# A change to a kernel

A Trainium2 kernel in raw Bass. Each change is traced through the code before it is run; then its result is given, and at the end why.

## The inputs

From the reference program:

~~~python
D_MODEL = 1024
BATCH = 1
SEQ = 512
DEPTH = 1
GRID_W = 64
CTX_LEN = 256
GLA_HEADS = 4
GLA_DK = 64
GLA_DV = 128
GLA_WIDTH = GLA_HEADS * GLA_DV
GATE_RANK = 16
GATE_NORMALIZER = 16.0
CHUNK = 64
POOL_WINDOWS = (2, 4, 8, 16)
POOL_GROUP = 128
POOL_WIDTH = POOL_GROUP * len(POOL_WINDOWS)
MIX_WIDTH = GLA_WIDTH + POOL_WIDTH
Q_COLS = GLA_HEADS * GLA_DK
K_COLS = GLA_HEADS * GLA_DK
V_COLS = GLA_WIDTH
G_COLS = GLA_WIDTH
A_COLS = 2 * GATE_RANK
P_COLS = POOL_WIDTH
OFF_K = Q_COLS
OFF_V = OFF_K + K_COLS
OFF_G = OFF_V + V_COLS
OFF_A = OFF_G + G_COLS
OFF_P = OFF_A + A_COLS
IN_COLS = OFF_P + P_COLS
N_GROUPS = 4
EXPERTS_PER_GROUP = 8
N_EXPERTS = N_GROUPS * EXPERTS_PER_GROUP
TOP_K_INNER = 2
D_EXPERT = 256
EPS = 1e-6
DEPTH_2 = 2
N_A_LAYERS = DEPTH_2 // 2
N_B_LAYERS = DEPTH_2 - N_A_LAYERS
GDN_HEADS = 8
GDN_DK = 128
GDN_DV = 128
GDN_KDIM = GDN_HEADS * GDN_DK
GDN_VDIM = GDN_HEADS * GDN_DV
QKV_DIM = 2 * GDN_KDIM + GDN_VDIM
CONV_WIDTH = 4
SB_HEADS = 8
def setup_inputs(seed=0):
    out = dict(first_inputs(seed))
    for name, value in second_inputs(seed + 1).items():
        if name != "x":
            out[name + "_2"] = value
    return out
def setup_inputs(seed=0):
    import zlib
    import numpy as np
    out = dict(_drawn_inputs(seed))
    spreads = {}
    factors = {'attn_norm_2': 5.377,
     'ffn_norm_2': 5.193,
     'gdn_o_gain_2': 8.0,
     'kv_norm_2': 23.134,
     'k_gain_2': 22.888,
     'sb_q_gain_2': 26.708}
    for name, (base, spread) in spreads.items():
        noise = np.random.default_rng([zlib.crc32(name.encode()), seed]).standard_normal(out[name].shape)
        drawn = base * np.exp(spread * noise) if base else spread * noise
        out[name] = __import__('jax').numpy.asarray(drawn.astype(out[name].dtype))
    for name, factor in factors.items():
        out[name] = (out[name] * factor).astype(out[name].dtype)
    return out
~~~

## The kernel

This version passes the check below. Parts that the changes do not touch are left out, as marked.

~~~python
from contextlib import ExitStack
import numpy as np
import concourse.bass as bass
from concourse import mybir
F32 = mybir.dt.float32
U8 = mybir.dt.uint8
F32R = mybir.dt.float32r
ALU = mybir.AluOpType
ACT = mybir.ActivationFunctionType
AX = mybir.AxisListType
P = 128
D = 1024
# ... lines 13 to 18 left out
SLOTS = 8
NEXP = 32
FF = 2816
FT = FF // P
# ... lines 23 to 37 left out
        self.at, n = {}, 0
# ... lines 39 to 88 left out
    blocks, at = [], {}
# ... lines 90 to 103 left out
def program(nc, xT, ctxT, stream, experts, small, params, heads8, wdec, table, windows, outT):
    with ExitStack() as ctx:
# ... lines 106 to 141 left out
        block_in = [kept_sem(f"block_in{s}") for s in range(SLOTS)]
        blocks_done = kept_sem("blocks_done")
        issued = [0]
        def load_blocks(sp, upto_block):
            upto_block = min(upto_block, STREAM.n)
            def one(b, i=None):
# ... lines 148 to 156 left out
                sp.dma_start(ring[:, s, :], src).then_inc(block_in[s], 16)
# ... lines 158 to 160 left out
            turns = (upto_block - issued[0]) // SLOTS
            if turns > 1:
                with sp.Fori(0, turns) as i:
                    for j in range(SLOTS):
                        one(issued[0] + j, i)
                issued[0] += turns * SLOTS
# ... lines 167 to 169 left out
        def block_here(pe, b, later=None):
            v = 16 * (b // SLOTS + 1)
            pe.wait_ge(block_in[b % SLOTS], v if later is None else later * 16 + v)
# ... lines 173 to 181 left out
        def apart(eng):
            eng.wait_ge(small_in, 16)
# ... lines 184 to 288 left out
        wd_zero, wd_in, wa_rounded, wa_split, w_rounded, w_split = (
# ... lines 290 to 296 left out
        with nc.Block() as block:
# ... lines 298 to 306 left out
            def _(pool):
# ... lines 308 to 311 left out
                for n, b in enumerate(ORDER):
# ... lines 313 to 315 left out
                    pool.wait_ge(block_in[s], 16 * (b // SLOTS + 1))
                    if n == 1:
                        pool.wait_ge(h_split, KT)
                    for h in range(2):
                        c = slice(h * 512, (h + 1) * 512)
                        pool.tensor_copy(w_hi[:, n % 2, c], ring[:, s, c]).then_inc(w_rounded, 1)
                        pool.wait_ge(w_rounded, 2 * n + h + 1)
# ... lines 323 to 923 left out
        def fast_project_out(name, act_in, first_block, gate, next_block, meanwhile=None, places=None):
            with ExitStack() as st:
# ... lines 926 to 930 left out
                a_rounded, a_split, w_rounded, used, added = (
                    sem(f"{name}_{n}") for n in ("a_rounded", "a_split", "w_rounded", "used", "added"))
                with nc.Block() as block:
# ... lines 934 to 950 left out
                    def _(act):
                        def round_block(n):
                            b = first_block + n
                            act.wait_ge(block_in[b % SLOTS], 16 * (b // SLOTS + 1))
                            if n >= 2:
                                act.wait_ge(used, n - 1)
                            act.activation(w_hi[:, n % 2, :], ring[:, b % SLOTS, :], ACT.Copy).then_inc(w_rounded, 1)
# ... lines 958 to 963 left out
                    def _(ve):
                        def rest_of_block(n):
                            ve.wait_ge(w_rounded, n + 1)
# ... lines 967 to 1020 left out
        one = sb("one", [P, 8, TT, 1], on=moe)
# ... lines 1022 to 1047 left out
        (o_a_rounded, o_a_split, o_w_rounded, o_used, o_added) = (
            sem(f"o_{n}") for n in ("a_rounded", "a_split", "w_rounded", "used", "added"))
# ... lines 1050 to 1085 left out
        with nc.Block() as block:
            def quads(eng):
                return eng.value_load(meta[0:1, TILES_MAX:TILES_MAX + 1], min_val=HALF // 2, max_val=PAIRS // 2)
            @block.sync
            def _(sp):
# ... lines 1091 to 1147 left out
                with sp.Fori(2, later) as i:
# ... lines 1149 to 1167 left out
            def _(pe):
# ... lines 1169 to 1311 left out
                with pe.Fori(2, quads(pe)) as i:
                    two_pairs(i, later_heavy, later_down)
            @block.scalar
            def _(act):
                def round_block(n):
                    b = BO + n
                    act.wait_ge(block_in[b % SLOTS], 16 * (b // SLOTS + 1))
# ... lines 1319 to 1358 left out
                with act.Fori(0, quads(act)) as i:
# ... lines 1360 to 1373 left out
            def _(pool):
# ... lines 1375 to 1410 left out
                turns = quads(pool)
# ... lines 1412 to 1416 left out
                with pool.Fori(0, turns) as i:
# ... lines 1418 to 1434 left out
            def _(ve):
# ... lines 1436 to 1513 left out
                key, place, base, less, over_, more, upto_, beyond_by = (ex_[:, n, :] for n in range(8))
# ... lines 1515 to 1523 left out
                step(ve.tensor_reduce(place.unsqueeze(2), before_, AX.X, ALU.add))
                assert n[0] == PLACED, n[0]
                step(ve.tensor_scalar(less, place, HALF - 0.5, float(LIGHT - HEAVY), ALU.is_ge, ALU.mult))
                step(ve.tensor_scalar(base, place, HALF - 0.5, float(HEAVY - P * HALF), ALU.is_ge, ALU.mult))
                step(ve.scalar_tensor_tensor(base, place, float(P), base, ALU.mult, ALU.add))
# ... lines 1529 to 1579 left out
                step(ve.tensor_tensor(place_of_, names_.unsqueeze(2).to_broadcast([1, NEXP, NEXP]),
                                      place[0:1, :].unsqueeze(1).to_broadcast([1, NEXP, NEXP]), ALU.is_equal))
# ... lines 1582 to 1593 left out
                with ve.Fori(0, quads(ve)) as i:
# ... lines 1595 to 1644 left out
        relay, h_rounded, h_split, w_rounded, w_split = (
# ... lines 1646 to 1657 left out
        with nc.Block() as block:
# ... lines 1659 to 1661 left out
            def turns(eng, one_turn, last):
                one_turn(0, None, False)
                with eng.Fori(0, HEADS // 2 - 2) as i:
# ... lines 1665 to 1672 left out
            def _(pe):
# ... lines 1674 to 1766 left out
                turns(pe, one_turn, lambda before: [sums(u, before) for u in range(2)])
            @block.gpsimd
            def _(pool):
                def rest_of_block(t, n):
                    pool.wait_ge(w_rounded, t * 8 + n + 1)
# ... lines 1772 to 1783 left out
                with pool.Fori(0, HEADS // 2 - 1) as i:
# ... lines 1785 to 1787 left out
            def _(act):
                def round_block(t, n):
                    s = (BG + n) % SLOTS
                    act.wait_ge(block_in[s], t * 16 + 16 * ((BG + n) // SLOTS + 1))
                    act.activation(g_w[:, n % 4, :], ring[:, s, :], ACT.Copy).then_inc(w_rounded, 1)
# ... lines 1793 to 1872 left out
                turns(act, one_turn, lambda before: None)
            @block.vector
            def _(ve):
# ... lines 1876 to 1967 left out
                turns(ve, one_turn, last_means)
# ... lines 1969 to 2298 left out
        eps_set, n_sum, n_root, n_inv, a_done, w_rounded, used, added = (
            sem(f"on_{n}") for n in ("eps_set", "sum", "root", "inv", "a_done", "w_rounded", "used", "added"))
# ... lines 2301 to 2331 left out
        def feed_forward(layer, came_used, came):
# ... lines 2333 to 2336 left out
            names = ("x_ready", "x_formed", "x_rounded", "x_split", "squared", "added_up", "summed", "root",
                     "formed", "w_rounded", "w_split", "product", "p_copied", "v_made", "u_made", "g_made",
                     "g_scaled", "silu", "u_scaled", "act_ready", "a_rounded", "a_split", "row_done", "last_row",
                     "added")
            (x_ready, x_formed, x_rounded, x_split, squared, added_up, summed, root,
             formed, w_rounded, w_split, product, p_copied, v_made, u_made, g_made,
             g_scaled, silu_done, u_scaled, act_ready, a_rounded, a_split, row_done, last_row,
             added) = (sem(f"ff_{n}{layer}") for n in names)
            TURN = 4
            turns = (FT - 2) // TURN
            A11, A21S, S2, S3, A12, S4, A22 = range(7)
# ... lines 2348 to 2350 left out
            def at(count, i, each):
                return count if i is None else i * (TURN * each) + count
# ... lines 2353 to 2369 left out
            def tensor(pe):
                def times(p, o, i=None):
# ... lines 2372 to 2390 left out
                    m.then_inc(product, 1)
# ... lines 2392 to 2397 left out
                with pe.Fori(0, turns) as i:
                    for q in range(TURN):
# ... lines 2400 to 2418 left out
            def round_down(act, f):
                b = B1 + f
                act.wait_ge(block_in[b % SLOTS], 16 * (b // SLOTS + 1))
                if f < 2:
                    act.wait_ge(product, 7 * (FT - 1) + 2 * f + 2)
                else:
                    act.wait_ge(row_done, f - 1)
                act.activation(d_w[:, f % 2, 0, :], ring[:, b % SLOTS, :], ACT.Copy).then_inc(w_rounded, 1)
            def rest_of_down(ve, f):
                ve.wait_ge(w_rounded, 7 * FT + f + 1)
                ve.tensor_tensor(d_w[:, f % 2, 1, :], ring[:, (B1 + f) % SLOTS, :], d_w[:, f % 2, 0, :].bitcast(F32),
                                 ALU.subtract).then_inc(blocks_done, 1)
            def round_row(act, f):
                if f >= 2:
                    act.wait_ge(row_done, f - 1)
                else:
                    act.wait_ge(product, 7 * (FT - 1) + S4 + 1)
# ... lines 2436 to 2451 left out
                if k < 4:
                    act.activation(x_hi(0)[:, k, :], res[:, k, 0:HT], ACT.Copy, scale=gain).then_inc(x_rounded, 1)
            def square_tile(act, k):
                if k >= 4:
                    act.wait_ge(added_up, k - 3)
                act.activation(sg[:, k and 1 + (k - 1) % 3, :], res[:, k, :], ACT.Square).then_inc(squared, 1)
            def scalar_beside(act, n):
                scale_tile(act, n)
                square_tile(act, n)
            def round_w(act, n, o, i=None):
                if o == A11:
                    act.wait_ge(block_in[block(n, 0, i)[0]], block(n, 0, i)[1])
                if o in (A21S, S2, S3, S4):
                    act.wait_ge(formed, at(4 * n + (A21S, S2, S3, S4).index(o) + 1, i, 4))
                if o in (A11, A12, A22) and n:
                    act.wait_ge(product, at(7 * (n - 1) + o + 1, i, 7))
                src = {A11: weights(n, 0, 0), A12: weights(n, 0, 1), A22: weights(n, 1, 1)}.get(o)
                act.activation(w_of(o, 0), raw_w(o) if src is None else src, ACT.Copy
                               ).then_inc(w_rounded, 1)
            def copy_first(act, p, i=None):
                act.wait_ge(product, at(7 * p + 1, i, 7))
                act.activation(p1, out_of(p, 0), ACT.Copy).then_inc(p_copied, 1)
            def gate(act, p, i=None):
                act.wait_ge(g_scaled, at(2 * p + 2, i, 2))
                act.activation(sg[:, p % 4, :], sg[:, p % 4, :], ACT.Silu).then_inc(silu_done, 1)
            def scalar(act):
                def round_x(o, formed_, part=slice(0, 4)):
                    act.wait_ge(x_formed, formed_)
                    act.activation(x_hi(o)[:, part, :], x_of(o)[:, part, :], ACT.Copy
                                   ).then_inc(x_rounded, 1)
                def one_pair(p, i=None):
                    copy_first(act, p, i)
                    for o in range(5):
                        round_w(act, p + 1, o, i)
                    gate(act, p, i)
                    for o in range(5, 7):
                        round_w(act, p + 1, o, i)
                for o in range(4):
                    round_w(act, 0, o)
                round_x(1, 1)
                scalar_beside(act, KT - 2)
                round_x(2, 2, slice(0, 3))
                scale_tile(act, KT - 1)
                round_x(2, 5, slice(3, 4))
                act.wait_ge(came_used, KT)
                round_w(act, 0, 4)
                square_tile(act, KT - 1)
                round_x(3, 7)
                copy_first(act, 0)
                round_w(act, 0, 5)
                round_x(4, 7)
                round_w(act, 0, 6)
                round_x(5, 7)
                act.wait_ge(root, 1)
                act.activation(rs[:, :], rs[:, :], ACT.Sqrt).then_inc(root, 1)
                round_x(6, 7)
                for o in range(5):
                    round_w(act, 1, o)
                gate(act, 0)
                for o in range(5, 7):
                    round_w(act, 1, o)
                with act.Fori(0, turns) as i:
                    for q in range(TURN):
                        one_pair(1 + q, i)
                copy_first(act, FT - 1)
                for f in range(2):
                    round_down(act, f)
                for f in range(2):
                    round_row(act, f)
                gate(act, FT - 1)
                for f in range(1, FT):
                    if f >= 2:
                        round_row(act, f)
                    if f + 1 < FT and f + 1 >= 2:
                        round_down(act, f + 1)
            def gpsimd(pool):
                pool.wait_ge(squared, 1)
                for k in range(1, KT):
                    pool.wait_ge(squared, k + 1)
                    if k > 1:
# ... lines 2532 to 2569 stand in the diff
                    m.then_inc(blocks_done, 2)
                else:
                    m.then_inc(w_split, 1)
            def vector_beside(ve, n):
                if n == 4:
                    ve.wait_ge(x_ready, 4)
                    form_x(ve, 1, 3, 0, slice(0, 4))
                    rest_of_x(ve, 0, 4)
                if n == KT - 3:
                    s, v = block(0, 0, None)
                    ve.wait_ge(block_in[s], v)
                    for o in (A21S, S2, S3):
                        form(ve, 0, o)
                    for o in (A11, A21S, S3):
                        rest_of_w(ve, 0, o)
                if n == KT - 2:
                    ve.wait_ge(x_ready, KT - 1)
                    ve.wait_ge(x_formed, 1)
                    form_x(ve, 2, 5, 1, slice(0, 3))
                    form_x(ve, 3, 5, 3, slice(0, 3))
                    ve.wait_ge(x_formed, 2)
                    form_x(ve, 6, 4, 2, slice(0, 3))
                    rest_of_x(ve, 1, 5, slice(0, 3))
                    rest_of_x(ve, 2, 6, slice(0, 3))
            def vector(ve, beside=None):
                def row_of(p, i, a, b):
                    return act_[:, p, a:b] if i is None else flat(act_[:, bass.ds(i * TURN + p, 1), a:b])
                def first_sums(p, i=None):
                    ve.wait_ge(p_copied, at(p + 1, i, 1))
                    ve.wait_ge(product, at(7 * p + 3, i, 7))
                    ve.tensor_tensor(q_sum, p1, out_of(p, 2), ALU.add).then_inc(v_made, 1)
                    ve.wait_ge(v_made, at(2 * p + 1, i, 2))
                    ve.tensor_tensor(w_sum, q_sum, out_of(p, 1), ALU.add).then_inc(v_made, 1)
                def up_late(p, i=None):
                    ve.wait_ge(v_made, at(2 * p + 2, i, 2))
                    ve.wait_ge(product, at(7 * p + 4, i, 7))
                    ve.tensor_tensor(row_of(p, i, HT, T), w_sum, out_of(p, 3), ALU.add).then_inc(u_made, 1)
                def gate_early(p, i=None):
                    ve.wait_ge(product, at(7 * p + 5, i, 7))
                    ve.tensor_tensor(sg[:, p % 4, 0:HT], out_of(p, 0), rs[:, 0:HT], ALU.mult).then_inc(g_scaled, 1)
                def gate_late(p, i=None):
                    ve.wait_ge(product, at(7 * p + 6, i, 7))
                    ve.tensor_tensor(sg[:, p % 4, HT:T], q_sum, out_of(p, 1), ALU.add).then_inc(g_made, 1)
                    ve.wait_ge(g_made, at(p + 1, i, 1))
                    ve.tensor_tensor(sg[:, p % 4, HT:T], sg[:, p % 4, HT:T], rs[:, HT:T], ALU.mult
                                     ).then_inc(g_scaled, 1)
                def up_early(p, i=None):
                    ve.wait_ge(product, at(7 * p + 7, i, 7))
                    ve.tensor_tensor(row_of(p, i, 0, HT), q_sum, out_of(p, 3), ALU.add).then_inc(u_made, 1)
                def gated(p, i=None):
                    ve.wait_ge(u_made, at(2 * p + 2, i, 2))
                    ve.wait_ge(silu_done, at(p + 1, i, 1))
                    ve.tensor_tensor(row_of(p, i, 0, T), row_of(p, i, 0, T), sg[:, p % 4, :], ALU.mult
# ... lines 2623 to 2639 stand in the diff
                    rest_of_w(ve, p + 1, A22, i)
                    gated(p, i)
                ve.sem_inc(act_ready, 4)
                last = slice(3, 4)
                ve.wait_ge(x_ready, KT)
                form_x(ve, 2, 5, 1, last)
                ve.wait_ge(x_formed, 5)
                form_x(ve, 6, 4, 2, last)
                rest_of_x(ve, 1, 5, last)
                rest_of_x(ve, 2, 7, last)
                form_x(ve, 3, 5, 3, last)
                rest_of_w(ve, 0, A12)
                form(ve, 0, S4)
                rest_of_w(ve, 0, S2)
                rest_of_x(ve, 3, 8)
                rest_of_w(ve, 0, S4)
                rest_of_x(ve, 4, 9)
                ve.wait_ge(summed, 1)
                ve.tensor_scalar(rs[:, :], ps[:, 3, :], 1.0 / D, EPS, ALU.mult, ALU.add).then_inc(root, 1)
                rest_of_w(ve, 0, A22)
                rest_of_x(ve, 5, 10)
                rest_of_x(ve, 6, 11)
                ve.wait_ge(root, 2)
                ve.reciprocal(rs[:, :], rs[:, :]).then_inc(root, 1)
                ve.wait_ge(root, 3)
                one_pair(0)
                with ve.Fori(0, turns) as i:
                    for q in range(TURN):
                        one_pair(1 + q, i)
                p = FT - 1
                for f in range(2):
                    scale_row(ve, f)
                first_sums(p)
                up_late(p)
                for f in range(2):
                    rest_of_down(ve, f)
                gate_early(p)
                gate_late(p)
                for f in range(2):
                    rest_of_row(ve, f)
                up_early(p)
                gated(p)
                scale_row(ve, 2)
                for f in range(1, FT):
                    if f >= 2:
                        rest_of_row(ve, f)
                        if f + 1 < FT:
                            scale_row(ve, f + 1)
                    if f + 1 < FT and f + 1 >= 2:
                        rest_of_down(ve, f + 1)
                for n, place in enumerate(PLACES):
                    ve.wait_ge(last_row, n + 1)
                    ve.tensor_tensor(res[:, place, :], ps[:, place, :], res[:, place, :], ALU.add
                                     ).then_inc(added, 1)
                    if beside is not None and n:
                        beside(ve, n - 1)
            return Part(tensor=tensor, scalar=scalar, vector=vector, gpsimd=gpsimd, scalar_beside=scalar_beside,
                        vector_beside=vector_beside, signals=(row_done, last_row, added))
        def last_heads(row_done, last_row, came):
            (copied, squared, summed, mean_read, rooted, inverted, normed, v_kept, h_rounded, h_split, w_rounded,
             used) = (sem(f"sb_{n}") for n in ("copied", "squared", "summed", "mean_read", "rooted", "inverted",
                                               "normed", "v_kept", "h_rounded", "h_split", "w_rounded", "used"))
            x_squared, x_added, x_summed, x_mean_read, x_eps_set, x_column, x_rooted = (
                sem(f"sb_x_{n}") for n in ("squared", "added", "summed", "mean_read", "eps_set", "column", "rooted"))
            h_hi, h_lo = t_places[0:2]
            kv_hi = over("t_kvhi", [P, KT, T], F32R, "mix")
            dead = home["tab"] + 4 * TABLES["level"].start
            kv_lo = over("t_kvlo", [P, KT, T], F32R, "tab", -(-(dead - 128) // 256) * 256 + 128 - home["tab"])
            sq_x = K
            x_mean = over("sb_mean", [P, T], F32, "St", 16384)
            x_eps = over("sb_eps", [P, 2, T], F32, "St", 18432)
            x_diag = over("sb_diag", [P, TT, P], F32, "St", 22528)
            x_inv = over("sb_inv", [P, TT, 1], F32, "St", 24576)
            sq = hctx[:, :, :].rearrange("p (j b) t -> p j (b t)", b=2)
            roots = [t_places[3][:, n, :] for n in range(8)]
            B2 = STREAM["sbq"].start
            TILES, BLOCKS = 2 * HEADS, 2 * HEADS + KT
            sums_after = {5: range(0, 4), 9: range(4, 8), 13: range(8, 12), 15: range(12, 16)}
            def bank(n):
                return ps[:, PLACES[n % 8], :]
# ... lines 2720 to 2756 left out
            def gpsimd(pool):
                pool.wait_ge(blocks_done, B2)
                for n in range(2):
                    pool.wait_ge(w_rounded, n + 1)
# ... lines 2761 to 2768 left out
            def round_block(act, n):
                s = (B2 + n) % SLOTS
                act.wait_ge(block_in[s], 16 * ((B2 + n) // SLOTS + 1))
# ... lines 2772 to 2775 left out
                act.activation(w_hi[:, n % 2, :], ring[:, s, :], ACT.Copy).then_inc(w_rounded, 1)
# ... lines 2777 to 2821 left out
            def vector(ve):
# ... lines 2823 to 2839 left out
                def rest_of_block(n):
                    ve.wait_ge(w_rounded, n + 1)
# ... lines 2842 to 2880 left out
        with nc.Block() as block:
# ... lines 2882 to 2947 left out
            def _(ve):
# ... lines 2949 to 2973 left out
                def rest_of_block(n):
                    ve.wait_ge(w_rounded, n + 1)
# ... lines 2976 to 3028 left out
            def _(act):
                def round_block(n):
                    b = BGO + n
                    act.wait_ge(block_in[b % SLOTS], 16 * (b // SLOTS + 1))
                    if n >= 2:
                        act.wait_ge(used, n - 1)
                    act.activation(w_hi[:, n % 2, :], ring[:, b % SLOTS, :], ACT.Copy).then_inc(w_rounded, 1)
# ... lines 3036 to 3194 left out
        a_rounded, a_split, w_rounded, used, added, stored = (
            sem(f"sbout_{n}") for n in ("a_rounded", "a_split", "w_rounded", "used", "added", "stored"))
        ff1 = feed_forward(1, used, added)
        with nc.Block() as block:
            @block.sync
            def _(sp):
                load_blocks(sp, STREAM.n)
                ff_added = ff1.signals[2]
                for n, place in enumerate(PLACES):
                    sp.wait_ge(ff_added, n + 1)
                    sp.dma_start(outT[place * P:(place + 1) * P, :], res[:, place, :]).then_inc(stored, 16)
# ... lines 3206 to 3222 left out
            def _(act):
                def round_block(n):
                    b = BSO + n
                    act.wait_ge(block_in[b % SLOTS], 16 * (b // SLOTS + 1))
                    if n >= 2:
                        act.wait_ge(used, n - 1)
                    act.activation(w_hi[:, n % 2, :], ring[:, b % SLOTS, :], ACT.Copy).then_inc(w_rounded, 1)
# ... lines 3230 to 3238 left out
            def _(ve):
                def rest_of_block(n):
                    ve.wait_ge(w_rounded, n + 1)
# ... lines 3242 to 3309 left out
~~~

## The check

Each version is built for the chip and then run in the instruction-level simulator with its race detector on. The run must end, and the outputs must be finite and agree with the reference within bounds. A version can fail by a data race, a semaphore race, a deadlock, NaN or inf, wrong values, a read of memory that it has not written, or a refusal by the build. The simulator fills memory that was never written with NaN and refuses most reads of bytes that still belong to an earlier tile.

## Change 1, to the kernel above

~~~diff
--- before.py
+++ after.py
@@ -2532,38 +2532,46 @@
                         pool.wait_ge(added_up, k - 1)
                     pool.tensor_tensor(sg[:, 0, :], sg[:, 0, :], sg[:, 1 + (k - 1) % 3, :], ALU.add
                                        ).then_inc(added_up, 1)
+                for o in (A21S, S2, S3, S4):
+                    form(pool, 1, o)
+                with pool.Fori(0, turns) as i:
+                    for q in range(TURN):
+                        for o in (A21S, S2, S3, S4):
+                            form(pool, 2 + q, o, i)
             def form_x(ve, out, one, two, part):
                 ve.tensor_tensor(x_of(out)[:, part, :], x_of(one)[:, part, :], x_of(two)[:, part, :], ALU.subtract).then_inc(x_formed, 1)
             def rest_of_x(ve, o, rounded, part=slice(0, 4)):
                 ve.wait_ge(x_rounded, rounded)
                 ve.tensor_tensor(x_lo(o)[:, part, :], x_of(o)[:, part, :],
                                  x_hi(o)[:, part, :].bitcast(F32), ALU.subtract).then_inc(x_split, 1)
-            def form(ve, n, o, i=None):
+            def form(eng, n, o, i=None):
                 place = raw_w(o)
                 if o == A21S:
                     s, v = block(n, 1, i)
-                    ve.wait_ge(block_in[s], v)
+                    eng.wait_ge(block_in[s], v)
                     if n:
-                        ve.wait_ge(product, at(7 * (n - 1) + A21S + 1, i, 7))
+                        eng.wait_ge(product, at(7 * (n - 1) + A21S + 1, i, 7))
                     one, two, op = weights(n, 1, 0), weights(n, 1, 1), ALU.add
                 if o == S2:
-                    ve.wait_ge(formed, at(4 * n + 1, i, 4))
+                    eng.wait_ge(formed, at(4 * n + 1, i, 4))
                     if n:
-                        ve.wait_ge(product, at(7 * (n - 1) + S2 + 1, i, 7))
+                        eng.wait_ge(product, at(7 * (n - 1) + S2 + 1, i, 7))
                     one, two, op = raw_w(A21S), weights(n, 0, 0), ALU.subtract
                 if o == S3:
                     if n:
-                        ve.wait_ge(product, at(7 * (n - 1) + S3 + 1, i, 7))
+                        eng.wait_ge(product, at(7 * (n - 1) + S3 + 1, i, 7))
                     one, two, op = weights(n, 0, 0), weights(n, 1, 0), ALU.subtract
                 if o == S4:
-                    ve.wait_ge(formed, at(4 * n + 2, i, 4))
+                    eng.wait_ge(formed, at(4 * n + 2, i, 4))
                     if n:
-                        ve.wait_ge(product, at(7 * (n - 1) + S4 + 1, i, 7))
+                        eng.wait_ge(product, at(7 * (n - 1) + S4 + 1, i, 7))
                     one, two, op = weights(n, 0, 1), raw_w(S2), ALU.subtract
-                ve.tensor_tensor(place, one, two, op).then_inc(formed, 1)
+                eng.tensor_tensor(place, one, two, op).then_inc(formed, 1)
             def rest_of_w(ve, n, o, i=None):
                 src = {A11: weights(n, 0, 0), A12: weights(n, 0, 1), A22: weights(n, 1, 1)}.get(o)
                 ve.wait_ge(w_rounded, at(7 * n + o + 1, i, 7))
+                if o in (A21S, S2):
+                    ve.wait_ge(formed, at(4 * n + 2 * o, i, 4))
                 m = ve.tensor_tensor(w_of(o, 1), raw_w(o) if src is None else src,
                                      w_of(o, 0).bitcast(F32), ALU.subtract)
                 if o == A22:
@@ -2623,17 +2631,13 @@
                                      ).then_inc(act_ready, 1)
                 def one_pair(p, i=None):
                     rest_of_w(ve, p + 1, A11, i)
-                    form(ve, p + 1, A21S, i)
                     first_sums(p, i)
-                    form(ve, p + 1, S2, i)
                     rest_of_w(ve, p + 1, A21S, i)
                     up_late(p, i)
-                    form(ve, p + 1, S3, i)
                     rest_of_w(ve, p + 1, S3, i)
                     gate_early(p, i)
                     rest_of_w(ve, p + 1, A12, i)
                     gate_late(p, i)
-                    form(ve, p + 1, S4, i)
                     rest_of_w(ve, p + 1, S2, i)
                     rest_of_w(ve, p + 1, S4, i)
                     up_early(p, i)
~~~

### Trace

**Step 1. The diff, hunk by hunk.**
- `gpsimd`: after the `added_up` loop, Pool runs `form(pool, 1, o)` for four operands, then `turns` trips of `form(pool, 2 + q, o, i)`. It touches `raw_w(A21S/S2/S3/S4)`, ring slots, `block_in`, `product` and `formed`.
- `form`: the engine parameter is renamed from `ve` to `eng`; waits and operands are otherwise unchanged.
- `rest_of_w`: a new wait on `formed` for A21S and S2, at `4*n + 2*o`.
- `one_pair`: four `form(ve, p + 1, ...)` calls are removed, and the waits inside them leave the Vector queue.
- Unchanged: `form(ve, 0, ...)` for A21S, S2 and S3 in `vector_beside`, and for S4 in `vector`.

**Step 2. Coverage of the forms.** `A11, A21S, S2, S3, A12, S4, A22 = range(7)`. FT = 2816/128 = 22 and turns = (22-2)/4 = 5. Vector forms n=0. Pool forms n=1, then n = 2+q+4i, which is 2..5 on trip 0, 10..13 on trip 2 and 18..21 on trip 4. Each n from 0 to 21 is formed exactly once, with four increments of `formed` each, 88 in all.

**Step 3. Legality on Pool.** The operands are `raw_w` places and `weights(...)`. The ring is a DMA target, hence SBUF. Are the `raw_w` places in SBUF? Their definition is left out, but they cannot be in PSUM if TensorE operands are made from them by ScalarE copies in the same way as from the ring; that inference is not proof, and the line is not printed. The operations are two-input add and subtract; of these the Trainium skill's GPSIMD page shows the add as ordinary `tensor_tensor` work. Nothing printed objects.

**Step 4. Pool reading its own output.** S2 reads `raw_w(A21S)` after `eng.wait_ge(formed, at(4*n+1))`, and S4 reads `raw_w(S2)` after `at(4*n+2)`. For n=1 these are 5 and 6. S2's wait at 5 needs all three early Vector increments, Vector's S4 and Pool's A21S, if nothing else increments. That value is reachable only with both, so it orders the read.

**Step 5. The new waits in `rest_of_w`.** A21S: 4n+2·1 = 4n+2, the S2 form. S2: 4n+2·2 = 4n+4, the S4 form. These make `product` carry the fact that the raw operand was consumed before the next form overwrites it. For n=1 they are 6 and 8. Does any cycle arise? `rest_of_w(ve, 1, S2)` waits 8, so Pool's S4 of n=1 must run, which needs `product` ≥ 6. `gate_late(0)`, just before it in the queue, already waits for 6. `rest_of_w(ve, 1, A21S)` waits 6, hence Pool's S2 needing `product` ≥ 3, and `first_sums(0)` already waits 3. No cycle there.

**Step 6. Ring release.** The A22 rest increments `blocks_done` by 2. Could it free blocks that Pool still reads? In `one_pair` it follows `rest_of_w(ve, p + 1, S2)`, whose wait on 4n+4 covers all four Pool forms of that n. Closed by that new wait for n ≥ 1.

**Step 7. The handover between Vector and Pool on `formed`.** Before the change one queue made every increment. Now two queues do. Vector brings it to 3 in `vector_beside` (A21S, S2, S3 of n=0). The fourth is meant to be Vector's `form(ve, 0, S4)`, in `vector`: after `rest_of_x(ve, 1, 5, last)`, `rest_of_x(ve, 2, 7, last)`, `form_x(ve, 3, ...)` and `rest_of_w(ve, 0, A12)`.

Pool's first form is A21S with n=1. Its waits are `block_in[s]` for that block and `product` ≥ 7·0 + 1 + 1 = 2. It has no wait on `formed`. Before it stands only the squares loop, ending with `squared` ≥ KT.

Question: does anything place Vector's S4 increment before Pool's first?

**Step 8. Following each of Pool's waits.**
- `squared` ≥ 8: ScalarE's `square_tile(act, KT - 1)` comes after `round_w(act, 0, 4)` and before `round_w(act, 0, 5)`, so it does not depend on `formed` = 4.
- `block_in`: `blocks_done` rises by 2 per pair, so a pair takes two ring blocks. The second pair's blocks fit in eight slots once older blocks of the previous phase are free. Nothing here depends on S4 of n=0.
- `product` ≥ 2: the first two products, A11 and A21S of pair 0. Their weights were rounded by the first calls of `for o in range(4): round_w(act, 0, o)` and split in `vector_beside`. Their x operands by index, x0 and x1, are complete at `rest_of_x(ve, 1, 5, last)`, which is earlier in Vector's queue than S4.

The PE waits inside `times` are left out. By index, product 2 needs nothing made after S4. Product 3 does: S2's rest comes after `form(ve, 0, S4)`. So Pool's second form is ordered behind it, but the first is not.

**Step 9. Who waits at the ambiguous value.** `round_w(act, 0, 5)` does `act.wait_ge(formed, 4*0 + 3 + 1)`, that is 4, before copying `raw_w(S4)`. With three increments in, either Vector's S4 or Pool's A21S of n=1 can give the fourth. If Pool's lands first, ScalarE reads `raw_w(S4)` before it is written.

The new wait `rest_of_w(ve, 0, S2)` is also `formed` ≥ 4, and Pool's increment can meet it in place of S4's. In that order, S4's read of `raw_w(S2)` is not proven done either.

Could `copy_first(act, 0)` order it? It waits `product` ≥ 1 on ScalarE, which says nothing about Vector's S4.

Timing may make the usual order benign, because two full products must pass before Pool moves, while Vector has only a few operations left. The ordering is still not enforced, and an ordering check works on enforced order.

**Step 10. Remaining waits.** From 5 upward every level needs both the Vector four and a prefix of the single Pool queue, since Pool's S2 of n=1 waits for 5 itself. In the loop `formed` has one producer. The fault is confined to level 4, once per layer.

**Step 11. Forecast.** No deadlock, range or release fault is visible. The finding is that `formed` ≥ 4 can be met by Vector's S4 of n=0 or Pool's A21S of n=1, with no printed order between those increments. The semaphore race is expected to be reported first; the resulting data race on `raw_w(S4)` ranks second. The remaining doubt is the PE waits left out, which could hold product 2 behind S4.

Verdict before the run: it fails with a semaphore race (chance of passing: 19 in 100).

### Result

The version failed with a semaphore race.

~~~text
SemaphoreRace: Pool (I-11887) increments semaphore 166:ff_formed0 from 4 to 5 and is not ordered after DVE (I-11103)'s wait for it >= 4, which can be met by DVE (I-11100) (incremented it to 4) and also by this update: on hardware the wait may pass after either.
~~~

## Trying a fix

Steps 7 and 9 found it: DVE's S4 (I-11100) makes `formed` 4, yet Pool's first A21S (I-11887, 4 to 5) is unordered against I-11103's wait. Pool must wait for 4. Pool's S2 also lost the wait on the first ring block's own `block_in`, formerly implied by `rest_of_w(..., A11)`.

~~~diff
--- before.py
+++ after.py
@@ -2533,4 +2533,5 @@
                     pool.tensor_tensor(sg[:, 0, :], sg[:, 0, :], sg[:, 1 + (k - 1) % 3, :], ALU.add
                                        ).then_inc(added_up, 1)
+                pool.wait_ge(formed, 4)
                 for o in (A21S, S2, S3, S4):
                     form(pool, 1, o)
@@ -2554,4 +2555,6 @@
                     one, two, op = weights(n, 1, 0), weights(n, 1, 1), ALU.add
                 if o == S2:
+                    s, v = block(n, 0, i)
+                    eng.wait_ge(block_in[s], v)
                     eng.wait_ge(formed, at(4 * n + 1, i, 4))
                     if n:
~~~

Before Pool adds, only Vector's four increments can bring `formed` to 4, so every Pool increment follows them. Vector's S4 waits for no Pool form, so no cycle appears. The `block(n, 0, i)` wait orders Pool's reads of `weights(n, 0, ...)` after their DMA, and `blocks_done` still follows all four forms. The left-out PE waits and the `raw_w` places remain the doubt; the extra waits inside the loop use a form ScalarE already uses. Chance of passing: 83 in 100.

The patched version passed the check.

The run confirms the patch as a whole, though not on a chip. Pool's wait for 4 cures the fault and keeps all the moved forms; it gives up only a start of Pool's first form before Vector's S4 of n=0. By the same argument a wait for `at(4 * n, i, 4)` in the A21S branch of `form`, under its `if n`, would also do; that was not run. The need of the `block(n, 0, i)` wait is not proven.

## Why change 1 failed

A wait for a count cannot tell whose increment met it. A further increment that could help to meet it must be ordered after the wait or after the increments that it counted. The message reports that Pool's increment is not ordered after Vector's wait and could meet it as well. Before the change, Vector's single queue made every increment of `formed`.

A chip could be harmed too: with Pool first, `round_w(act, 0, 5)` could copy `raw_w(S4)` before it is written. That order was not run, and nothing shown measures its likelihood.

The trace in hindsight. The forecast was right. Steps 7 to 9 decided it: Pool's first form "has no wait on `formed`", and "Pool's increment can meet it" names the reported wait, after first treating ScalarE's wait at the same value. One inference is false: step 3 argues from ScalarE's copies that the `raw_w` places cannot be in PSUM, but the Trainium skill's PSUM page lets ScalarE read PSUM, so such a copy shows nothing about where they are; the verdict did not rest on it. The trace also never asks what orders Pool's reads of `weights(n, 0, ...)` after their DMA, for which the patch adds its second wait. Recounted: 88 increments, thresholds 6 and 8 for n=1, `product` 2, 3 and 6 all hold.

Step 3's place of `raw_w`, step 8's ring blocks and the PE waits rest on left-out lines. The result settles the last doubt: product 2 does not order Pool behind S4. The patched version settles that Pool is accepted for these operands. The early read of `raw_w(S4)`, ranked second in step 11, is excluded there, since only Vector's four increments can bring `formed` to 4.

To carry over. When part of a sequence of increments moves to a second engine, check every wait that the new engine's increments could help to meet: each increment that the wait is not meant to count must be ordered after the wait or after the increments that it counts.
